# A change to a kernel

A Trainium2 kernel in raw Bass. Each change is traced through the code before it is run; then its result is given, and at the end why.

## The inputs

From the reference program:

~~~python
D_MODEL = 2048
BATCH = 1
SEQ = 256
DEPTH = 2
N_EVEN = (DEPTH + 1) // 2
N_ODD = DEPTH // 2
HEAD_DIM = 128
FOX_HEADS = (D_MODEL // 2) // HEAD_DIM
RET_HEADS = (D_MODEL // 2) // HEAD_DIM
FOX_WIDTH = FOX_HEADS * HEAD_DIM
RET_WIDTH = RET_HEADS * HEAD_DIM
Q_BLOCK = 128
RET_CHUNK = 128
S5_WIDTH = D_MODEL // 2
S5_GROUP = 16
S5_GROUPS = S5_WIDTH // S5_GROUP
S5_STATE = 64
CONV_WIDTH = D_MODEL // 2
CONV_K = 3
MEM_LEN = 256
XA_HEADS = 4
XA_HEAD_DIM = 128
XA_WIDTH = XA_HEADS * XA_HEAD_DIM
D_FF = 4 * D_MODEL
EVEN_IN = 3 * FOX_WIDTH + FOX_HEADS + 4 * RET_WIDTH
ODD_IN = S5_WIDTH + 3 * CONV_WIDTH
MIX_OUT = FOX_WIDTH + RET_WIDTH
EPS = 1e-6
ROPE_BASE = 10000.0
kernel_name = 'hybrid_fox_retnet_s5_shortconv_trunk'
F32 = jnp.float32
~~~

The reference program's inputs, by name, type and shape:

~~~text
x: float32 [1, 256, 2048]
mem: float32 [1, 256, 2048]
norm_mix: float32 [2, 2048]
norm_xattn: float32 [2, 2048]
norm_mlp: float32 [2, 2048]
norm_mem: float32 [2048]
norm_final: float32 [2048]
ab_w_in: float32 [1, 2048, 7176]
ab_b_forget: float32 [1, 8]
ab_w_out: float32 [1, 2048, 2048]
cd_w_in: float32 [1, 2048, 4096]
s5_a_re: float32 [1, 64, 64]
s5_a_im: float32 [1, 64, 64]
s5_b_re: float32 [1, 64, 64, 16]
s5_b_im: float32 [1, 64, 64, 16]
s5_c_re: float32 [1, 64, 16, 64]
s5_c_im: float32 [1, 64, 16, 64]
s5_d: float32 [1, 64, 16]
s5_log_step: float32 [1, 64, 64]
s5_w_glu: float32 [1, 1024, 1024]
conv_w: float32 [1, 3, 1024]
cd_w_out: float32 [1, 2048, 2048]
xa_wq: float32 [2, 2048, 512]
xa_wkv: float32 [2, 2048, 1024]
xa_wo: float32 [2, 512, 2048]
mlp_w1: float32 [2, 2048, 8192]
mlp_w2: float32 [2, 8192, 2048]
~~~

## The kernel

This version passes the check below. Parts that the changes do not touch are left out, as marked.

~~~python
from contextlib import ExitStack
import concourse.bass as bass
import numpy as np
from concourse import mybir
F32 = mybir.dt.float32
F32R = mybir.dt.float32r
BF16 = mybir.dt.bfloat16
I32 = mybir.dt.int32
ACT = mybir.ActivationFunctionType
ALU = mybir.AluOpType
AX = mybir.AxisListType
P = 128
# ... lines 13 to 15 left out
NB = 512
BLOCKS = D // NB
FF = 4 * D
# ... lines 19 to 22 left out
CHUNK = 1024
CHUNKS = FF // CHUNK
G, GC, ST = 64, 16, 64
Q = G // 2
T8 = 8
J = L // T8
GW = T8 * GC
# ... lines 30 to 34 left out
    def at(self, what, plus=0, by=1):
# ... lines 36 to 39 left out
    def bump(self, what, k=1):
        self.n[what] = self.n.get(what, 0) + k
        return self.at(what)
# ... lines 43 to 50 left out
def plan(kind, order=(0, 1, 2, 3), kbase=0):
# ... lines 52 to 66 left out
def trunk(nc, x, mem, norm_mix, norm_xattn, norm_mlp, norm_mem, norm_final, ab_w_in, ab_b_forget,
# ... lines 68 to 71 left out
    with ctx:
        def sb(name, shape, dt=F32):
            return ctx.enter_context(nc.sbuf_tensor(name, shape, dt))
        def sem(name):
            return ctx.enter_context(nc.semaphore(name))
# ... lines 77 to 83 left out
        ident = sb("ident", [P, P])
# ... lines 85 to 99 left out
        def view(at, n, pattern=None, p=P, **sizes):
            assert at + n <= A_SIZE
            a = arena[0:p, at:at + n]
            return a.rearrange(pattern, **sizes) if pattern else a
# ... lines 104 to 108 left out
        s5b = view(4480, 1024, "p (r q c) -> p r q c", r=2, q=Q)
        s5c = view(5504, 1024, "p (r q c) -> p r q c", r=2, q=Q)
        pw = view(6528, 576, "p (r k q) -> p r k q", r=2, k=9)
        pb = view(7104, 512, "p (r k q) -> p r k q", r=2, k=8)
# ... lines 113 to 115 left out
        etab = view(1024, 1024, "p (b q r w) -> p b q r w", b=2, q=2, r=2)
        vtmp = view(2048, 288)
        gtmp = view(2336, 288)
        vtmp2 = view(2624, 288)
        gtmp2 = view(4192, 288)
# ... lines 121 to 128 stand in the diff
        hid = view(0, 1024, "p (b n) -> p b n", b=4)
        rot = view(1024, 1024, "p (t n) -> p t n", t=TOK)
        rtmp = view(2048, 1024, "p (a t h n) -> p a t h n", a=2, t=TOK, h=4)
# ... lines 132 to 139 left out
        fbias = [view(at_, 4 * 384, "p (h n) -> p h n", h=4) for at_ in (1024, 6144)]
# ... lines 141 to 152 left out
        CB = J // T8
# ... lines 154 to 167 left out
        rc = [view(at_, 512) for at_ in (4160, 4672)]
        a8x = view(10432, 512, "p (r k q) -> p r k q", r=2, k=T8)
# ... lines 170 to 172 left out
        a8 = sb("a8", [P, 2, T8, Q])
        onat = view(9408, 1024, "p (t n) -> p t n", t=TOK)
        yy = view(6336, 2048, "p (t n) -> p t n", t=TOK)
        sg = view(4096, 2048, "p (t n) -> p t n", t=TOK)
        gfin = view(6144, 2048)
        fin = view(2048, 4096, "p (t n) -> p t n", t=TOK)
# ... lines 179 to 184 stand in the diff
        uc_d = nc.dram_tensor("uc_d", [G, L, GC], F32, kind="Internal").ap()
        kv_d = nc.dram_tensor("kv_d", [2, P, 1024], F32, kind="Internal").ap()
        t_d = nc.dram_tensor("t_d", [P, G, GW], F32, kind="Internal").ap()
        c_d = nc.dram_tensor("c_d", [8, L], F32, kind="Internal").ap()
        y_d = nc.dram_tensor("y_d", [2, L, Q * GC], F32, kind="Internal").ap()
# ... lines 190 to 198 left out
        at_full = sem("at_full")
        at_free = [sem(f"at_free{b}") for b in range(2)]
# ... lines 201 to 208 left out
        cst = {n: sem(f"ld_{n}") for n in ("id", "cst", "grow", "mrow", "mem", "x", "s5", "ff", "tri", "skip", "gf")}
# ... lines 210 to 221 left out
        t_out = sem("t_out")
        s5_par, s5_sin, s5_lam, s5_inv, s5_pw = (sem(n) for n in (
            "s5_par", "s5_sin", "s5_lam", "s5_inv", "s5_pw"))
# ... lines 225 to 231 stand in the diff
        u_out = sem("u_out")
        uc_in, et_in = ([sem(f"{n}{b}") for b in range(3)] for n in ("uc_in", "et_in"))
        ca_in = [sem(f"ca_in{b}") for b in range(4)]
# ... lines 235 to 243 left out
        par_of = {n: i for i, n in enumerate((
            "lre", "lim", "ls", "step", "k", "r", "e", "mag", "th", "ph", "sin", "cos",
# ... lines 246 to 248 left out
        FW = 1024
        E_COL = {"fq": 0, "fk": FW, "fv": 2 * FW, "rq": 3 * FW + 8, "rk": 4 * FW + 8,
                 "rv": 5 * FW + 8, "rg": 6 * FW + 8}
# ... lines 252 to 267 stand in the diff
        OB = 4 + 14 + 4 + 2 + 4 + 8 * CHUNKS - 1
        block = ctx.enter_context(nc.Block())
        def wait_freed(eng, p, back):
# ... lines 271 to 278 left out
        def table_parts(coef, power, q0, n):
            shape = [P, 2, n, GC]
            cr, ci = (coef[:, r, q0:q0 + 2, :].unsqueeze(2).to_broadcast(shape) for r in range(2))
# ... lines 282 to 287 stand in the diff
            return t[:, i // 2, 2 * (i % 2):2 * (i % 2) + 2]
        def split_weights(t, kind, i):
            v = t[:, i % RING]
            return v.rearrange("p a n -> p (a n)").rearrange("p (k n) -> p k n", k=8) if kind in ("heads", "query") else v
# ... lines 292 to 294 left out
        def _(sp):
            p = Place()
            p.n = {"half": 0, "unit": 0}
            def slab(i, src, first=False):
                if not first:
                    sp.wait_ge(lo_ready, p.at("half", 2 * i + 2 - 8))
                sp.dma_start(raw[:, i], src.rearrange("(k p) n -> p k n", p=P)).then_inc(raw_landed[i], 16)
            def load(kind, w, cols, order=(0, 1, 2, 3), row0=0, first=False, hook=None):
                for i in range(RING):
                    if kind == "query":
                        sp.wait_ge(lo_ready, p.at("half", 2 * i + 2 - 8))
                        for e, (hh, kh) in enumerate(Q_ORDER[2 * i:2 * i + 2]):
                            sp.dma_start(half_weights(raw, kind, 2 * i + e),
                                         w[kh * 1024:(kh + 1) * 1024, hh * P:(hh + 1) * P]
                                         .rearrange("(k p) n -> p k n", p=P)).then_inc(raw_landed[i], 16)
                        continue
                    if kind == "heads":
                        if not first:
                            sp.wait_ge(lo_ready, p.at("half", 2 * i + 2 - 8))
                        sp.dma_start(raw[:, i].rearrange("p a (b n) -> p (a b) n", b=2),
                                     w[(i // 2) * 1024:(i // 2 + 1) * 1024,
# ... lines 316 to 321 stand in the diff
                            sp.wait_ge(lo_ready, p.at("half", 2 * i + 2 - 8))
                        for b in range(2):
                            sp.dma_start(raw[:, i, 2 * b:2 * b + 2], w[i * 256:(i + 1) * 256, b * NB:(b + 1) * NB]
                                         .rearrange("(k p) n -> p k n", p=P)).then_inc(raw_landed[i], 16)
                        continue
                    if kind in ("full", "wide"):
                        c, r = cols[0], order[i] * NB
                    elif kind == "pair":
                        c, r = cols[i % 2], (i // 2) * NB
                    elif kind == "seq":
                        c, r = cols[i // 2], (i % 2) * NB
                    else:
                        c, r = cols[i], 0
                    rows = slice(row0 + r, row0 + r + NB) if isinstance(row0, int) else bass.ds(row0 + r, NB)
                    cc = slice(c, c + NB) if isinstance(c, int) else bass.ds(c, NB)
                    slab(i, w[rows, cc], first)
                    if hook:
# ... lines 339 to 359 stand in the diff
            sp.dma_start(ident[:, :], eye).then_inc(cst["id"], 16)
            for e in range(2):
                sp.dma_start(memt[:, :, e * L:(e + 1) * L], mem[0].rearrange("(t p) n -> p t n", p=P)[
                    :, :, e * L:(e + 1) * L]).then_inc(mem_in[0] if e else mem_first, 16)
                sp.dma_start(raw[:, 0, 2 * e:2 * e + 2], xa_wkv[0][e * L:(e + 1) * L, 0:NB]
                             .rearrange("(k p) n -> p k n", p=P)).then_inc(raw_landed[0] if e else raw_first, 16)
            def small_loads():
                for r0, src in ((MIX, norm_mix), (XAT, norm_xattn), (MLP, norm_mlp)):
                    sp.dma_start(grow[r0:r0 + 32, :], src.rearrange("l (k p) -> (l k) p", p=P))\
                        .then_inc(cst["grow"], 16)
                sp.dma_start(crow[0:24, :], conv_w[0].rearrange("s (k p) -> (s k) p", p=P)).then_inc(cst["grow"], 16)
# ... lines 371 to 377 left out
            for dst, src in ((mask[:, :], causal), (cs[:, :, :, :], rope.rearrange("p (a t n) -> p a t n", a=2, t=TOK)),
                             (bfor[:, :], ab_b_forget[0:1, :].to_broadcast([P, 8]))):
                sp.dma_start(dst, src).then_inc(cst["cst"], 16)
# ... lines 381 to 384 left out
            for n in range(2):
                load("full", xa_wkv[1], [n * NB])
            for name, g in E_UNITS:
                load("full", ab_w_in[0], [E_COL[name] + g * NB])
            for n in range(BLOCKS):
                load("full", ab_w_out[0], [n * NB], order=OUT_ORDER)
            load("query", xa_wq[0], [0])
            load("mixed", xa_wo[0], [n * NB for n in range(4)])
            mlp(0, TAB_CHUNKS)
            def s5_loads(s):
                ks = [k for k in (s - X8_T - 6, s - X8_T - 5) if 0 <= k < 8]
# ... lines 396 to 402 stand in the diff
                        P * k:P * (k + 1)]).then_inc(uc_in[k % 3], 16)
                for k in ks:
                    if k >= 3:
                        sp.wait_ge(at_full, at_before_x + k - 2)
                    sp.dma_start(ETb[k % 3], et_d[:, 4 * k:4 * k + 4]).then_inc(et_in[k % 3], 16)
                for k in (s - Y_T - 4, s - Y_T - 3):
                    if 0 <= k < 16:
                        b = k % 4
                        if k == 0:
                            sp.wait_ge(t_out, 16 * T8)
                            for c in range(2):
                                sp.wait_ge(ca_out[c], 16 * 8)
                            sp.wait_ge(ca_zero, 2)
                        sp.wait_ge(at_full, at_before_y + max(k - 3, 0))
                        for g in range(2):
                            ln = slice(64 * g, 64 * g + 64)
# ... lines 419 to 424 left out
            for o in range(2):
                load("pair", cd_w_out[0], [2 * o * NB, (2 * o + 1) * NB], row0=1024,
                     hook=lambda i, o=o: s5_loads(8 * (8 + o) + 2 * i))
            load("seq", s5_w_glu[0], [0, NB])
            load("pair", cd_w_out[0], [0, NB])
            sp.wait_ge(at_full, at_before_y + 16)
            sp.wait_ge(kv_out, 32)
            sp.dma_start(kvk[:, :, :], kv_d[0].rearrange("p (h n) -> p h n", h=4)).then_inc(kv_in, 16)
            sp.dma_start(kvv[:, :, :], kv_d[1].rearrange("p (t n) -> p t n", t=TOK)).then_inc(kv_in, 16)
# ... lines 434 to 437 left out
            for t in range(TOK):
                sp.wait_ge(fin_ready, t + 1)
                sp.dma_start(out[0][t * P:(t + 1) * P, D // 2:D], fin[:, t, D // 2:D]).then_inc(out_done, 16)
            sp.wait_ge(out_done, 16 * BLOCKS)
        @block.tensor
        def _(pe):
# ... lines 444 to 551 left out
            def open_at():
                n = p.n.setdefault("at", 0)
                if n >= 2:
                    pe.wait_ge(at_free[n % 2], n // 2)
                return at[:, n % 2, :]
            def close_at(last):
                last.then_inc(at_full, 1)
                p.bump("at")
# ... lines 560 to 579 left out
            def s5_rows():
                pe.wait_ge(cst["s5"], 16 * 15)
                bank = open_at()
                close_at(pe.transpose(bank[:, 0:96], s5row[0:96, :], ident[0:96, 0:96]))
                for r in range(2):
                    bank = open_at()
# ... lines 586 to 601 stand in the diff
                        ln = 2 * GC * (2 * r + q)
                        last = mm(bank[ln:ln + 2 * GC, 0:GW], eb[:, b, q, r, :], cz[b][:, q, r, 0:GW])
                close_at(last)
            def s5_params(t):
                if t == ROWS_T:
# ... lines 607 to 615 stand in the diff
                    if i == 5:
                        pe.wait_ge(x_in[u], 16)
                        transpose_block(h[:, :, u * NB:(u + 1) * NB], x_tok, 4 * u)
# ... lines 619 to 636 left out
            def forget_turn():
                n = p.n["at"] - 1
                pe.wait_ge(at_free[n % 2], n // 2 + 1)
# ... lines 640 to 655 left out
            def ret_out(g, hh):
                b = hh % 2
                pe.wait_ge(at_free[decayed[hh][0]], decayed[hh][1])
# ... lines 659 to 835 left out
            def wide_unit(tok, after):
                n0, par_ = p.n["at"], p.n["block"] % 2
                banks = [at[:, (n0 + d) % 2, :] for d in range(2)] + [acc[:, 2 * par_ + d, :] for d in range(2)]
                for i in range(HALVES):
# ... lines 840 to 844 left out
                    for hh, o in enumerate(banks):
                        if i == 0 and hh < 2:
                            pe.wait_ge(at_free[(n0 + hh) % 2], (n0 + hh) // 2)
# ... lines 848 to 856 left out
                        if i == 7 and hh < 3:
                            last.then_inc(at_full if hh < 2 else wide_done, 1)
# ... lines 859 to 892 left out
            def mlp(final, params=None, tables=None):
                apart = TAB_CHUNKS if tables else ()
                trips = CHUNKS - 2 - len(apart)
                def step(first, last, beside=None, t0=0):
                    def u_after(u):
                        def after(i):
                            if first and u == 0:
                                after_pairs(i)
                            if beside:
                                beside(t0 + 8 * u + i)
                        return after
                    if first:
                        wide_unit(x_tok, u_after(0))
                    else:
                        hidden_unit(x_tok, u_after(0))
                    hidden_unit(x_tok, u_after(1))
                    for j in range(4):
                        y_tok[2 * j] = (hid_ready, p.at("hid", j + 1))
                    p.bump("hid", 4)
                    unit("pair", yt, y_tok, u_after(2))
                    def last_after(i):
                        if i == 0:
                            h_block(0, 2)
                        if i == 2:
                            h_block(1, 1)
                    if last and final:
                        final_pair(y_tok)
                    else:
                        unit("pair", yt, y_tok, last_after if last else u_after(3))
# ... lines 922 to 940 left out
            def s5_x(k):
# ... lines 942 to 947 left out
                for q in range(4):
                    for r in range(2):
                        for s in range(2):
                            ln = slice(64 * s, 64 * s + 64)
# ... lines 952 to 1013 left out
        def _(act):
# ... lines 1015 to 1018 left out
            def link(ins):
                steps[0] += 1
                ins.then_inc(act_step, 1)
                act.wait_ge(act_step, steps[0])
# ... lines 1023 to 1062 left out
            def copy_tp(dsts):
                for dst, w in dsts:
                    act.wait_ge(tp_full, p.at("tp", 1))
                    act.activation(dst, tp[:, p.n["tp"] % 2, 0:w], ACT.Copy).then_inc(tp_free[p.n["tp"] % 2], 1)
# ... lines 1067 to 1083 left out
            def at_copy(copies):
                n = p.n["at"]
                act.wait_ge(at_full, n + 1)
                for dst, src in copies(at[:, n % 2, :]):
                    last = act.activation(dst, src, ACT.Copy)
                last.then_inc(at_free[n % 2], 1)
                p.bump("at")
            act.dma_start(mrow[0:16, :], norm_mem.rearrange("(k p) -> k p", p=P)).then_inc(cst["mrow"], 16)
            act.wait_ge(tp_full, 1)
            act.activation(gain[:, MEM:MEM + 16], tp[:, 0, 0:16], ACT.Copy).then_inc(tp_free[0], 1)
# ... lines 1094 to 1096 left out
            def s5_params(t):
                if t == ROWS_T + 3:
                    at_copy(lambda bank: [(par[:, 0:3, :].rearrange("p k q -> p (k q)"), bank[:, 0:96])])
                    for r in range(2):
                        at_copy(lambda bank: [(s5c[:, r].rearrange("p q c -> p (q c)"), bank)])
                if t == SIN_T:
                    act.wait_ge(s5_par, 1)
# ... lines 1104 to 1123 stand in the diff
                for q in range(2):
                    act.dma_start(k_d.rearrange("c (s k q) w -> k q s c w", s=2, q=2)[k, q],
                                  ksb[2 * GC * q:2 * GC * (q + 1), :]).then_inc(k_out, 16)
# ... lines 1127 to 1165 left out
            def softmax_exp(causal, scale=None, row=None):
# ... lines 1167 to 1173 left out
                last.then_inc(*((sm_exp, 1) if causal else (at_free[n % 2], 1)))
# ... lines 1175 to 1177 left out
            def hi_head(kt):
                act.wait_ge(tp_full, p.at("tp", 1))
                act.activation(yt[0][:, kt, :], tp[:, p.n["tp"] % 2, 0:L], ACT.Copy).then_inc(hi_put, 1)
# ... lines 1181 to 1200 left out
            def even_slots(e, i):
                prev = E_UNITS[e - 1] if e else None
                if e == 0 and i == 3:
                    act.wait_ge(half_used, p.at("half"))
                    act.wait_ge(cst["ff"], 16)
                    act.activation(wf2[:, :, 0:8], wff[:, :, 0:8], ACT.Copy).then_inc(ff_hi, 1)
# ... lines 1207 to 1256 left out
            def ro_copy(hh):
                act.wait_ge(tp_full, p.at("tp", 1))
                b = p.n["tp"] % 2
                act.activation(ro[:, :, hh * P:(hh + 1) * P], tp[:, b, 0:L].rearrange("p (t n) -> p t n", t=TOK),
                               ACT.Copy).then_inc(tp_free[b], 1)
# ... lines 1262 to 1333 left out
            def hidden_squares(j, kt0, wide):
                if wide and j == 0:
                    for n in (wide_at[0], wide_at[0] + 1):
                        act.wait_ge(at_free[n % 2], n // 2 + 1)
# ... lines 1338 to 1344 left out
            def mlp(layer, row, next_row, final, params=None, tables=None):
                apart = TAB_CHUNKS if tables else ()
# ... lines 1347 to 1349 left out
                def step(first, last, beside=None, t0=0):
                    def slot_of(u):
                        def slot(i):
                            if beside:
                                beside(t0 + 8 * u + i)
                            if u in (1, 2) and i in (2, 4):
                                hidden_squares(i // 2 - 1, 4 * (u - 1), first and u == 1)
                            if first and u == 0:
                                if i == 1:
                                    hi_parts(xt, 4, MLP + 16 * layer)
                                pair_slots(i, MLP + 16 * layer)
                                if i == 6:
                                    root(row)
                            if last and u == 3:
                                if i == 2:
                                    h_squares(0, 2)
                                if i == 4:
                                    h_squares(1, 1)
                                if not final and i in (3, 5):
                                    hi_parts(xt, 0 if i == 3 else 4, next_row)
                        return slot
                    for u, kind in enumerate(("wide" if first else "heads", "heads", "pair", "pair")):
                        unit(kind, slot_of(u))
# ... lines 1373 to 1389 left out
            def s5_slots(t):
                k = t - 3 - X8_T
                if 0 <= k < 8:
                    act.wait_ge(tp_full, p.at("tp", 1))
                    b = p.n["tp"] % 2
                    act.activation(UT[:, :, 4 * k:4 * k + 4, :], tp[:, b, 0:2 * 4 * J].rearrange(
                        "p (r q j) -> p r q j", q=4, r=2), ACT.Copy).then_inc(tp_free[b], 1)
# ... lines 1397 to 1404 left out
                if 0 <= k < 16:
# ... lines 1406 to 1412 left out
                    act.wait_ge(at_free[n % 2], n // 2 + 1)
                    act.dma_start(y_d.rearrange("s (j i) n -> (s j) i n", i=T8)[
                        :, :, 2 * GC * k:2 * GC * (k + 1)], Yc[:, b]).then_inc(y_out[b], 16)
            def odd_slots(o, i):
# ... lines 1417 to 1434 left out
                if prev and prev[0] == "gb" and i == 5:
                    for b in range(2):
                        act.wait_ge(gb_prod, 2 * prev[1] + b + 1)
                        act.activation(yt[0][:, 8 + 4 * prev[1] + 2 * b:8 + 4 * prev[1] + 2 * b + 2, :],
                                       cv[:, 2 * b:2 * b + 2, :], ACT.Copy).then_inc(hi_put, 1)
# ... lines 1440 to 1447 stand in the diff
            unit("pair", lambda i: odd_slots(8, i))
            def conv_out_slots(i):
# ... lines 1450 to 1457 left out
            unit("pair", conv_out_slots)
# ... lines 1459 to 1497 left out
            for t in range(TOK):
# ... lines 1499 to 1510 left out
                act.activation(hb, hb, ACT.Copy, scale=rstd[:, 7, t:t + 1]).then_inc(fin_act, 1)
# ... lines 1512 to 1514 left out
        def _(dve):
# ... lines 1516 to 1519 left out
            def link(ins):
                steps[0] += 1
                ins.then_inc(dve_step, 1)
                dve.wait_ge(dve_step, steps[0])
            def unit(kind="full", slot=None):
                for i in range(HALVES):
                    dve.wait_ge(hi_ready, p.at("half", i + 1))
                    dve.tensor_tensor(split_weights(wlo, kind, i), half_weights(raw, kind, i),
                                      split_weights(whi, kind, i).bitcast(F32), ALU.subtract).then_inc(lo_ready, 1)
# ... lines 1529 to 1583 left out
                if t == SIN_T - 1:
                    dve.wait_ge(s5_lam, 1)
                    dve.reciprocal(par[:, par_of["t2"], :], par[:, par_of["t1"], :]).then_inc(s5_inv, 1)
# ... lines 1587 to 1593 stand in the diff
                    dve.wait_ge(at_free[n % 2], n // 2 + 1)
                    dve.tensor_tensor(ksb[:, 112:112 + GC], ksb[:, 112:112 + GC], skip[:, k, :],
                                      ALU.add).then_inc(k_sum, 1)
                part = [(k, t - t0) for k, t0 in enumerate(DVE_T) if 0 <= t - t0 < 4]
                if not part:
# ... lines 1599 to 1606 stand in the diff
                    if k == 0:
# ... lines 1608 to 1622 stand in the diff
                    dve.tensor_tensor(t1, cr, pr_, ALU.mult)
                    link(dve.tensor_tensor(t2, ci, pi_, ALU.mult))
                else:
                    if k >= 2:
                        dve.wait_ge(ca_out[b], 16 * (k // 2))
                    dve.tensor_tensor(cz[b][:, :, 0, :].rearrange("p q (i c) -> p q i c", i=9), t1, t2, ALU.add)\
                       .then_inc(s5_re, 1)
# ... lines 1630 to 1649 left out
            def softmax_max(causal, scale=None, row=None, ahead=0):
                n, m = p.n["at"] + ahead, p.bump("sm") - 1
                dve.wait_ge(at_full, n + 1)
                if causal:
# ... lines 1654 to 1660 left out
                    last.then_inc(at_free[n % 2], 1)
                    dve.wait_ge(at_free[n % 2], n // 2 + 1)
# ... lines 1663 to 1673 left out
            def softmax_norm(causal, ahead=0):
                n, m = p.n["at"], p.n["sm"] - 1 - ahead
                dve.wait_ge(*((sm_exp, m + 1) if causal else (at_free[n % 2], n // 2 + 1)))
# ... lines 1677 to 1702 left out
            def decay(g, hh):
                n = p.n["at"]
                dve.wait_ge(at_full, n + 1)
                dve.wait_ge(dec_in[hh % 2], 16 * (2 * g + hh // 2 + 1))
                dve.tensor_tensor(pT[:, hh % 2, 0:L + P], at[:, n % 2, 0:L + P], dec[:, hh % 2, :], ALU.mult)\
                   .then_inc(at_free[n % 2], 1)
# ... lines 1709 to 1721 left out
            def even_slots(e, i):
                prev = E_UNITS[e - 1] if e else None
                two_back = E_UNITS[e - 2] if e >= 2 else None
                if e == 0 and i == 4:
# ... lines 1726 to 1729 left out
                    dve.tensor_tensor(twin[:, :], ident[0:16, 0:8], ident[0:16, 8:16], ALU.add).then_inc(ff_split, 1)
                if e == 1 and i == 1:
                    n = p.n["at"]
                    dve.wait_ge(at_full, n + 1)
                    dve.tensor_reduce(zT16[:, :], at[0:16, n % 2, :].rearrange("p (a n) -> p n a", a=2), AX.X,
                                      ALU.add).then_inc(at_free[n % 2], 1)
# ... lines 1736 to 1741 left out
                if e == 1 and i == 4:
                    p.bump("at")
                    n = p.n["at"]
                    dve.wait_ge(at_full, n + 1)
# ... lines 1746 to 1750 left out
                    last.then_inc(at_free[n % 2], 1)
                    p.bump("at")
                    dve.wait_ge(at_free[n % 2], n // 2 + 1)
                    dve.scalar_tensor_tensor(out=lgt[:, 1], in0=lgt[:, 0], scalar=-1.0, in1=lgt[:, 0],
                                             op0=ALU.mult, op1=ALU.max).then_inc(ff_z, 1)
                if e == 1 and i == 6:
                    dve.wait_ge(ff_act, 1)
                    dve.scalar_tensor_tensor(out=lgt[:, 0], in0=lgt[:, 0], scalar=0.0, in1=lgt[:, 3],
                                             op0=ALU.min, op1=ALU.subtract).then_inc(ff_log, 1)
                if e == 2 and i == 3:
                    n = p.n["at"]
                    dve.wait_ge(at_free[n % 2], n // 2 + 1)
# ... lines 1763 to 1839 left out
            def mlp(layer, m, next_row, final, params=None, tables=None):
                n_wide = p.n["at"]
                p.bump("at", 2)
                def hidden_sum(hh, wide=False):
                    if wide and hh < 2:
                        n = n_wide + hh
                        dve.wait_ge(at_full, n + 1)
                        dve.tensor_reduce(hid[:, hh, :], at[:, n % 2, :].rearrange("p (a n) -> p n a", a=2), AX.X,
                                          ALU.add).then_inc(at_free[n % 2], 1)
# ... lines 1849 to 1851 left out
                    else:
                        dve.wait_ge(half_used, p.at("half", 0 if wide else hh - 3))
# ... lines 1854 to 1858 left out
                def hidden_lo(j, kt0):
                    dve.wait_ge(hid_sq, p.at("hid", 1))
                    k = kt0 + 2 * j
                    dve.tensor_tensor(yt[1][:, k:k + 2, :], hid[:, 2 * j:2 * j + 2, :],
                                      yt[0][:, k:k + 2, :].bitcast(F32), ALU.subtract).then_inc(hid_ready, 1)
                    p.bump("hid")
                apart = TAB_CHUNKS if tables else ()
                trips = CHUNKS - 2 - len(apart)
                def step(first, last, beside=None, t0=0):
                    def slot_of(u):
                        def slot(i):
                            if u in (1, 2):
                                if first and u == 1:
                                    if i == 1:
                                        for hh in range(4):
                                            hidden_sum(hh, True)
                                elif i < 4:
                                    hidden_sum(i)
                                if i in (3, 5):
                                    hidden_lo(i // 2 - 1, 4 * (u - 1))
                            if u == 0 and first:
                                if i == 1:
                                    lo_parts(xt, 4, MLP + 16 * layer)
                                pair_slots(i, MLP + 16 * layer)
                                if i == 6:
                                    mean_square(m)
                                if i == 7:
                                    rms(m, root_count(m))
                                    dve.wait_ge(rstd_ready, m + 1)
                                    link(dve.tensor_tensor(rstd[:, 13 + layer, :], rstd[:, m, :], rstd[:, m, :],
                                                           ALU.mult))
                            elif u == 0:
                                if i == 1:
                                    add_block(2, 2, -2, 13 + layer)
                                if i == 3:
                                    add_block(3, 1, 0, 13 + layer)
                            if u == 3:
                                if i == 1:
                                    add_block(0, 2, -2, 13 + layer)
                                if i == 3:
                                    add_block(1, 1, 0, 13 + layer)
                                if last and not final and i in (4, 6):
                                    lo_parts(xt, 0 if i == 4 else 4, next_row)
                            if beside:
                                beside(t0 + 8 * u + i)
                        return slot
                    for u, kind in enumerate(("wide" if first else "heads", "heads", "pair", "pair")):
                        unit(kind, slot_of(u))
# ... lines 1907 to 1911 left out
                for k in range(len(apart)):
                    step(False, False, tables, 32 * k)
                step(False, True)
            def xq_first(i):
# ... lines 1916 to 1919 left out
                if i == 5:
                    mean_square(2)
                if i == 6:
# ... lines 1923 to 1929 stand in the diff
                    dve.wait_ge(tp_free[(n + b) % 2], (n + b) // 2 + 1)
                for s in range(3):
# ... lines 1932 to 1939 left out
                    link(last)
# ... lines 1941 to 1950 left out
            def scan(m):
                if m == 0:
                    dve.tensor_scalar(a8x[:, 0], a8[:, 1], -1.0, None, ALU.mult)
                    link(dve.tensor_copy(a8x[:, 1], a8[:, 1]))
                    for n in (at_before_x + 6, at_before_x + 7):
                        dve.wait_ge(at_free[n % 2], n // 2 + 1)
                if m < T8 - 1:
                    i = m + 1
                    wide = [P, 2, CB, Q]
# ... lines 1960 to 1962 left out
                else:
                    c = (m - T8 + 1) // 2 + 1
                    r = slice(0, T8 // 2) if (m - T8 + 1) % 2 == 0 else slice(T8 // 2, T8)
                    wide = [P, 2, T8 // 2, Q]
# ... lines 1967 to 2073 left out
        def _(pool):
            steps = [0]
            def link(ins):
                steps[0] += 1
                ins.then_inc(pool_step, 1)
                pool.wait_ge(pool_step, steps[0])
            def tt(o, a, b, op):
                link(pool.tensor_tensor(o, a, b, op))
# ... lines 2082 to 2093 left out
            def load_decay(g, hh):
                n = at_before_ret + 4 * g + hh - 2
                if g or hh >= 2:
                    pool.wait_ge(at_free[n % 2], n // 2 + 1)
# ... lines 2098 to 2135 left out
            def fox_bias(g):
                c3 = c_d[4 * g:4 * g + 4, :].unsqueeze(0)
                pool.dma_start(fbias[g][:, :, 0:P], c3[:, :, 0:P].to_broadcast([P, 4, P])).then_inc(c_in[g], 16)
                pool.dma_start(fbias[g][:, :, P:P + L], c3.to_broadcast([P, 4, L])).then_inc(c_in[g], 16)
# ... lines 2140 to 2163 left out
            for q in range(2):
                for t in range(2):
                    pool.dma_start(skip[2 * GC * q + GC * t:2 * GC * q + GC * (t + 1)], s5_d.rearrange(
                        "a (s k q) c -> q s a k c", s=2, q=2)[q, t].to_broadcast([GC, 16, GC]))\
                        .then_inc(cst["skip"], 16)
            pool.memset(eb, 0.0).then_inc(tab_zero, 1)
# ... lines 2170 to 2176 stand in the diff
                ts(k, v, 1.4426950408889634, 12582912.0, ALU.mult, ALU.add)
                ts(k, k, -12582912.0, None, ALU.add)
                ts(k, k, 128.0, -127.0, ALU.min, ALU.max)
# ... lines 2180 to 2250 left out
            pool.tensor_scalar(pw[:, 1, :, :], pw[:, 1, :, :], -1.0, None, ALU.mult).then_inc(prep_done, 1)
            pool.wait_ge(prep_done, 1)
            for k in range(16):
                b, q0 = k % 2, 2 * k
                if k == 0:
                    link(pool.memset(ksb[:, 0:112], 0.0))
                    eye4 = [ident[0:4 * GC, GC * v:GC * (v + 1)] for v in range(4)]
                    tt(same, eye4[0], eye4[1], ALU.add)
                    tt(same, same, eye4[2], ALU.add)
                    tt(same, same, eye4[3], ALU.add)
                    pool.wait_ge(cst["skip"], 64)
                    tt(skip, skip, same.unsqueeze(1).to_broadcast([4 * GC, 16, GC]), ALU.mult)
# ... lines 2263 to 2276 stand in the diff
                tt(t1, cr, pi_, ALU.mult)
# ... lines 2278 to 2284 stand in the diff
                pool.wait_ge(s5_im, k + 1)
            pool.wait_ge(k_out, 32 * 16)
            for i in range(T8):
                pool.dma_start(t_d[i * GC:(i + 1) * GC], k_d[:, :, 112 - GC * i:240 - GC * i]).then_inc(t_out, 16)
            for g in range(2):
# ... lines 2290 to 2292 left out
                for t in range(TOK):
                    pool.dma_start(uc_d.rearrange("g (t p) c -> t p g c", t=TOK)[
                        t, :, g * Q:(g + 1) * Q, :], onat[:, t, :].rearrange("p (g c) -> p g c", c=GC))\
# ... lines 2296 to 2310 left out
            for b in range(2):
                wait_block(OB + 8 + 4 + 2 + 4 + 2 + 4 + 8 * CHUNKS - 1 - 4 + b)
# ... lines 2313 to 2347 left out
~~~

## The check

Each version is built for the chip and then run in the instruction-level simulator with its race detector on. The run must end, and the outputs must be finite and agree with the reference within bounds. A version can fail by a data race, a semaphore race, a deadlock, NaN or inf, wrong values, a read of memory that it has not written, or a refusal by the build. The simulator fills memory that was never written with NaN and refuses most reads of bytes that still belong to an earlier tile.

## Change 1, to the kernel above

~~~diff
--- before.py
+++ after.py
@@ -121,8 +121,10 @@
         vtmp3 = view(2912, 288)
         ksb = view(3200, 240, p=2 * 2 * GC)
         same = view(3440, GC, p=2 * 2 * GC)
-        skip = view(8192, 256, "p (k c) -> p k c", p=2 * 2 * GC, k=16)
-        ets = view(3680, 512)
+        vlast, glast = (view(at_, 64, "p (a q c) -> p a q c", a=2, q=2) for at_ in (3456, 3520))
+        skip = view(3680, 256, "p (k c) -> p k c", p=2 * 2 * GC, k=16)
+        fac = view(8192, 2048, "p (b f q r w) -> p b f q r w", b=2, f=2, q=2, r=2)
+        fput = [view(8192 + 512 * v, 512) for v in range(3)]
         cz = [view(at_, 576, "p (q r w) -> p q r w", q=2, r=2) for at_ in (7616, 10240)]
         eb = view(10816, 256, "p (b q r w) -> p b q r w", b=2, q=2, r=2)
         nat = view(0, 1024, "p (t n) -> p t n", t=TOK)
@@ -179,6 +181,8 @@
         acc = ctx.enter_context(nc.psum_tensor("acc", [P, 4, NB], F32))
         tp = ctx.enter_context(nc.psum_tensor("tp", [P, 2, NB], F32))
         at = ctx.enter_context(nc.psum_tensor("at", [P, 2, NB], F32))
+        fb_d = nc.dram_tensor("fb_d", [GC, Q, 2, P], F32, kind="Internal").ap()
+        fp_d = nc.dram_tensor("fp_d", [T8, Q, 2, P], F32, kind="Internal").ap()
         et_d = nc.dram_tensor("et_d", [P, Q, 2, GW], F32, kind="Internal").ap()
         ca_d = nc.dram_tensor("ca_d", [P, Q, 2, 144], F32, kind="Internal").ap()
         k_d = nc.dram_tensor("k_d", [GC, G, 240], F32, kind="Internal").ap()
@@ -225,7 +229,9 @@
         s5_re, s5_im = sem("s5_re"), sem("s5_im")
         s5_used = sem("s5_used")
         k_part, k_sum = sem("k_part"), sem("k_sum")
-        et_out, k_out = sem("et_out"), sem("k_out")
+        f_put = sem("f_put")
+        f_out, f_in = sem("f_out"), [sem(f"f_in{b}") for b in range(2)]
+        et_out, k_out = [sem(f"et_out{b}") for b in range(2)], sem("k_out")
         ca_out = [sem(f"ca_out{b}") for b in range(2)]
         prep_done, tab_zero = sem("prep_done"), sem("tab_zero")
         ksb_zero = sem("ksb_zero")
@@ -252,16 +258,18 @@
         O_UNITS = [("u", 0), ("u", 1), ("h", 0), ("gc", 0), ("gb", 0), ("h", 1), ("gc", 1), ("gb", 1)]
         O_COL = {"u": 0, "h": 1024, "gb": 2048, "gc": 3072}
         OUT_ORDER = (2, 3, 0, 1)
-        TAB_CHUNKS = (4, 5, 6)
-        DVE_T = [max(6 * k - 2, 0) for k in range(16)]
-        CHUNK_T = [6 * k + 1 for k in range(16)]
+        TAB_CHUNKS = (3, 4, 5, 6)
+        FACTOR_T, STORE_T = (0, 2, 4), 16
+        DVE_T = [32 + 6 * k - 2 for k in range(16)]
+        CHUNK_T = [32 + 6 * k + 1 for k in range(16)]
         ROWS_T, SIN_T = 8, 29
         X8_T, SCAN_T, Y_T = 25, 39, 53
         SCALE = float(HD) ** -0.5
         at_before_ret = 3
         at_before_rows = at_before_ret + 8 + 8 + 4 + 2
-        at_before_tab = at_before_rows + 3
-        at_before_x = at_before_tab + 2 * 16
+        at_before_factors = at_before_rows + 3
+        at_before_tab = at_before_factors + 3
+        at_before_x = at_before_tab + 16
         at_before_y = at_before_x + 8
         gains_put = [4, 3]
         tp_before_u = 3 + 2 * (4 + 4 + 2 + 8 + 2) + 8 + 16 + 2 * 12 + 8
@@ -282,6 +290,9 @@
             pr_, pi_ = (power[:, r, 0:n, q0:q0 + 2].rearrange("p i q -> p q i").unsqueeze(3).to_broadcast(shape)
                         for r in range(2))
             return cr, ci, pr_, pi_
+        def last_parts(q0):
+            return ([s5b[:, r, q0:q0 + 2, :] for r in range(2)],
+                    [pb[:, r, T8 - 1, q0:q0 + 2].unsqueeze(2).to_broadcast([P, 2, GC]) for r in range(2)])
         def half_weights(t, kind, i):
             if kind in ("heads", "query"):
                 return t[:, i // 2].rearrange("p a n -> p (a n)").rearrange("p (k h n) -> p h k n", k=8, h=2)[:, i % 2]
@@ -316,6 +327,8 @@
                                        slice(cols[0] + (i % 2) * 256, cols[0] + (i % 2 + 1) * 256)
                                        if isinstance(cols[0], int) else bass.ds(cols[0] + (i % 2) * 256, 256)]
                                      .rearrange("(k p) n -> p k n", p=P)).then_inc(raw_landed[i], 16)
+                        if hook:
+                            hook(i)
                         continue
                     if kind == "mixed" and i < 2:
                         if not first:
@@ -339,21 +352,44 @@
                         hook(i)
                 p.bump("half", 8)
                 p.bump("unit")
+            def factor_loads(s):
+                if s == STORE_T:
+                    for a in range(2):
+                        sp.wait_ge(f_put, a + 1)
+                        for t in range(2):
+                            sp.dma_start(fb_d.rearrange("c (v q) r w -> v q c (r w)", q=8)[2 * a + t],
+                                         fput[a][:, 256 * t:256 * (t + 1)]).then_inc(f_out, 16)
+                    sp.wait_ge(f_put, 3)
+                    sp.dma_start(fp_d.rearrange("(h m) q r w -> (m q) h (r w)", h=2), fput[2]).then_inc(f_out, 16)
+                k = (s - 28) // 6
+                if (s - 28) % 6 == 0 and 0 <= k < 16:
+                    if k == 0:
+                        sp.wait_ge(f_out, 16 * 5)
+                    if k >= 2:
+                        sp.wait_ge(s5_re, k - 1)
+                        sp.wait_ge(s5_im, k - 1)
+                    for f, v in enumerate((fb_d, fp_d)):
+                        rows = v[:, 2 * k:2 * k + 2].rearrange("m q r w -> m (q r w)").unsqueeze(1 if f else 0)
+                        sp.dma_start(fac[:, k % 2, f].rearrange("p q r w -> p (q r w)"),
+                                     rows.to_broadcast([T8, GC, 512])).then_inc(f_in[k % 2], 16)
             def mlp(layer, apart=()):
-                def step(c, first=False):
+                def step(c, first=False, t0=None):
                     w1, w2 = mlp_w1[layer], mlp_w2[layer]
-                    load("wide" if first else "heads", w1, [c * CHUNK])
-                    load("heads", w1, [c * CHUNK + NB])
-                    load("pair", w2, [0, NB], row0=c * CHUNK)
-                    load("pair", w2, [2 * NB, 3 * NB], row0=c * CHUNK)
+                    def hook(u):
+                        return None if t0 is None else lambda i: factor_loads(t0 + 8 * u + 2 * i)
+                    load("wide" if first else "heads", w1, [c * CHUNK], hook=hook(0))
+                    load("heads", w1, [c * CHUNK + NB], hook=hook(1))
+                    load("pair", w2, [0, NB], row0=c * CHUNK, hook=hook(2))
+                    load("pair", w2, [2 * NB, 3 * NB], row0=c * CHUNK, hook=hook(3))
                 trips = CHUNKS - 2 - len(apart)
                 step(0, True)
                 with sp.Fori(0, trips) as r:
                     p.enter(r, {"half": 32, "unit": 4})
                     step(r + 1)
                     p.leave(trips)
-                for c in (*apart, CHUNKS - 1):
-                    step(c)
+                for v, c in enumerate(apart):
+                    step(c, t0=32 * v)
+                step(CHUNKS - 1)
             def load_mem(b):
                 sp.dma_start(memt[:, :, b * NB:(b + 1) * NB], mem[0].rearrange("(t p) n -> p t n", p=P)[
                     :, :, b * NB:(b + 1) * NB]).then_inc(mem_in[b], 16)
@@ -396,7 +432,8 @@
                 for k in ks:
                     if k == 0:
                         sp.wait_ge(u_out, 64)
-                        sp.wait_ge(et_out, 16 * 16)
+                        for b in range(2):
+                            sp.wait_ge(et_out[b], 16 * 8)
                     if k >= 3:
                         sp.wait_ge(tp_full, tp_before_u + k - 2)
                     sp.dma_start(Ucb[k % 3], uc_d.rearrange("(s q) (j i) c -> (q j) s (i c)", s=2, i=T8)[
@@ -586,16 +623,21 @@
                     for t in range(4):
                         last = pe.transpose(bank[:, t * P:(t + 1) * P], craw[:, r, t, :], ident[:, :])
                     close_at(last)
+            def s5_factors(v):
+                if v == 0:
+                    assert p.n["at"] == at_before_factors
+                    pe.wait_ge(prep_done, 1)
+                bank = open_at()
+                for t in range(2):
+                    for r in range(2):
+                        block = pb[:, r, 4 * t:4 * t + 4, :] if v == 2 else s5b[:, r, 8 * (2 * v + t):8 * (2 * v + t + 1), :]
+                        last = pe.transpose(bank[:, (2 * t + r) * P:(2 * t + r + 1) * P],
+                                            block.rearrange("p a b -> p (a b)"), ident[:, :])
+                close_at(last)
             def s5_chunk(k):
                 b = k % 2
                 pe.wait_ge(s5_re, k + 1)
                 pe.wait_ge(s5_im, k + 1)
-                bank = open_at()
-                for q in range(2):
-                    for r in range(2):
-                        last = pe.transpose(bank[:, (2 * q + r) * P:(2 * q + r + 1) * P],
-                                            etab[:, b, q, r, :], ident[:, :])
-                close_at(last)
                 bank = open_at()
                 for r in range(2):
                     for q in range(2):
@@ -607,9 +649,10 @@
                     assert p.n["at"] == at_before_rows
                     s5_rows()
             def s5_tables(t):
-                if t == 0:
-                    assert p.n["at"] == at_before_tab
+                if t in FACTOR_T:
+                    s5_factors(FACTOR_T.index(t))
                 if t in CHUNK_T:
+                    assert p.n["at"] == at_before_tab + CHUNK_T.index(t)
                     s5_chunk(CHUNK_T.index(t))
             for u in range(4):
                 def after(i, u=u):
@@ -1104,20 +1147,22 @@
                     act.activation(par[:, par_of["sin"], :], par[:, par_of["th"], :], ACT.Sin)
                     act.activation(par[:, par_of["cos"], :], par[:, par_of["ph"], :], ACT.Sin).then_inc(s5_sin, 1)
             def s5_tables(t):
+                if t - 4 in FACTOR_T:
+                    n = p.n["at"]
+                    act.wait_ge(at_full, n + 1)
+                    act.activation(fput[FACTOR_T.index(t - 4)], at[:, n % 2, :], ACT.Copy).then_inc(f_put, 1)
+                    p.bump("at")
                 if t - 4 not in CHUNK_T:
                     return
                 k = CHUNK_T.index(t - 4)
                 b = k % 2
-                if k:
-                    act.wait_ge(et_out, 16 * k)
-                at_copy(lambda bank: [(ets, bank)])
                 n = p.n["at"]
                 act.wait_ge(*((k_out, 32 * k) if k else (ksb_zero, 1)))
                 act.wait_ge(at_full, n + 1)
                 act.activation(ksb[:, 112:240], at[2 * 2 * GC:P, n % 2, 0:GW], ACT.Copy).then_inc(k_part, 1)
                 p.bump("at")
-                act.wait_ge(at_free[(n - 1) % 2], (n - 1) // 2 + 1)
-                act.dma_start(et_d[:, 2 * k:2 * k + 2].rearrange("p q r w -> p (q r w)"), ets).then_inc(et_out, 16)
+                act.dma_start(et_d[:, 2 * k:2 * k + 2].rearrange("p q r w -> p (q r w)"),
+                              etab[:, b].rearrange("p q r w -> p (q r w)")).then_inc(et_out[b], 16)
                 act.dma_start(ca_d[:, 2 * k:2 * k + 2].rearrange("p q r w -> p (q r w)"),
                               cz[b].rearrange("p q r w -> p (q r w)")).then_inc(ca_out[b], 16)
                 act.wait_ge(k_sum, k + 1)
@@ -1440,8 +1485,8 @@
                         p.bump("his")
                         p.bump("tp")
                 s5_slots(8 * o + i)
-            act.wait_ge(et_out, 16 * 16)
             for b in range(2):
+                act.wait_ge(et_out[b], 16 * 8)
                 act.wait_ge(ca_out[b], 16 * 8)
             for o in range(8):
                 unit("full", lambda i, o=o: odd_slots(o, i))
@@ -1587,7 +1632,7 @@
             def re_tables(t):
                 if t - 4 in CHUNK_T:
                     k = CHUNK_T.index(t - 4)
-                    n = at_before_tab + 2 * k + 1
+                    n = at_before_tab + k
                     dve.wait_ge(k_part, k + 1)
                     dve.tensor_tensor(ksb[:, 112:240], at[0:2 * 2 * GC, n % 2, 0:GW], ksb[:, 112:240],
                                       ALU.add).then_inc(at_free[n % 2], 1)
@@ -1599,8 +1644,7 @@
                     return
                 (k, part), = part
                 b, q0 = k % 2, 2 * k
-                e = etab[:, b, :, 0, :].rearrange("p q (i c) -> p q i c", i=T8)
-                tv = vtmp3[:, 0:2 * GW].rearrange("p (q i c) -> p q i c", q=2, i=T8)
+                e, tv = etab[:, b, :, 0, :], vtmp3[:, 0:2 * P].rearrange("p (q w) -> p q w", q=2)
                 t1 = vtmp2.rearrange("p (q i c) -> p q i c", q=2, i=9)
                 t2 = vtmp.rearrange("p (q i c) -> p q i c", q=2, i=9)
                 if part == 0:
@@ -1608,15 +1652,21 @@
                         dve.wait_ge(prep_done, 1)
                         dve.wait_ge(tab_zero, 1)
                     if k >= 2:
-                        dve.wait_ge(at_full, at_before_tab + 2 * (k - 1))
-                    br, bi, pbr, pbi = table_parts(s5b, pb, q0, T8)
+                        dve.wait_ge(at_full, at_before_tab + k - 1)
+                        dve.wait_ge(et_out[b], 16 * (k // 2))
+                    dve.wait_ge(f_in[b], 32 * (k // 2 + 1))
+                    (br, bi), (pbr, pbi) = ((fac[:, b, f, :, r, :] for r in range(2)) for f in range(2))
                     dve.tensor_tensor(e, br, pbr, ALU.mult)
-                    link(dve.tensor_tensor(tv, bi, pbi, ALU.mult))
+                    dve.tensor_tensor(tv, bi, pbi, ALU.mult)
+                    (br, bi), (pbr, pbi) = last_parts(q0)
+                    dve.tensor_tensor(vlast[:, 0], br, pbr, ALU.mult)
+                    link(dve.tensor_tensor(vlast[:, 1], bi, pbi, ALU.mult))
                 elif part == 1:
-                    link(dve.tensor_tensor(e, e, tv, ALU.subtract))
+                    dve.tensor_tensor(e, e, tv, ALU.subtract)
                     for s in range(2):
                         ln = slice(64 * s, 64 * s + 64)
-                        last = dve.tensor_copy(eb[ln, b, :, 0, s * GC:(s + 1) * GC], e[ln, :, T8 - 1, :])
+                        last = dve.tensor_tensor(eb[ln, b, :, 0, s * GC:(s + 1) * GC], vlast[ln, 0], vlast[ln, 1],
+                                                 ALU.subtract)
                     link(last)
                 elif part == 2:
                     cr, ci, pr_, pi_ = table_parts(s5c, pw, q0, 9)
@@ -1923,7 +1973,7 @@
                     rms(2, root_count(2))
             attention_and_out(0, xq_first, 2, MLP)
             mlp(0, 3, MIX + 16, False, s5_params, re_tables)
-            p.bump("at", 2 * 16)
+            p.bump("at", 3 + 16)
             def convolve(g):
                 n = p.n["tp"]
                 for b in range(2):
@@ -2170,7 +2220,7 @@
             pool.wait_ge(tab_zero, 1)
             T = {n: par[:, i, :] for n, i in par_of.items()}
             X = [ptmp[:, i, :] for i in range(16)]
-            for n in range(at_before_rows, at_before_tab):
+            for n in range(at_before_rows, at_before_factors):
                 pool.wait_ge(at_free[n % 2], n // 2 + 1)
             def exp_into(o, v, tmp):
                 k, r, y, t = tmp
@@ -2263,14 +2313,18 @@
                     pool.memset(gtmp[:, 0:1], 0.0).then_inc(ksb_zero, 1)
                     pool.wait_ge(ksb_zero, 1)
                 if k >= 2:
-                    pool.wait_ge(at_full, at_before_tab + 2 * (k - 1))
+                    pool.wait_ge(at_full, at_before_tab + k - 1)
                     pool.wait_ge(ca_out[b], 16 * (k // 2))
-                e = etab[:, b, :, 1, :].rearrange("p q (i c) -> p q i c", i=T8)
-                br, bi, pbr, pbi = table_parts(s5b, pb, q0, T8)
-                tv = gtmp[:, 0:2 * GW].rearrange("p (q i c) -> p q i c", q=2, i=T8)
+                    pool.wait_ge(et_out[b], 16 * (k // 2))
+                pool.wait_ge(f_in[b], 32 * (k // 2 + 1))
+                e, tv = etab[:, b, :, 1, :], gtmp[:, 0:2 * P].rearrange("p (q w) -> p q w", q=2)
+                (br, bi), (pbr, pbi) = ((fac[:, b, f, :, r, :] for r in range(2)) for f in range(2))
                 tt(e, br, pbi, ALU.mult)
                 tt(tv, bi, pbr, ALU.mult)
                 tt(e, e, tv, ALU.add)
+                (br, bi), (pbr, pbi) = last_parts(q0)
+                tt(glast[:, 0], br, pbi, ALU.mult)
+                tt(glast[:, 1], bi, pbr, ALU.mult)
                 cr, ci, pr_, pi_ = table_parts(s5c, pw, q0, 9)
                 t1 = gtmp2.rearrange("p (q i c) -> p q i c", q=2, i=9)
                 t2 = gtmp.rearrange("p (q i c) -> p q i c", q=2, i=9)
@@ -2278,7 +2332,7 @@
                 tt(t2, ci, pr_, ALU.mult)
                 for s in range(2):
                     ln = slice(64 * s, 64 * s + 64)
-                    link(pool.tensor_copy(eb[ln, b, :, 1, s * GC:(s + 1) * GC], e[ln, :, T8 - 1, :]))
+                    tt(eb[ln, b, :, 1, s * GC:(s + 1) * GC], glast[ln, 0], glast[ln, 1], ALU.add)
                 last = pool.tensor_tensor(cz[b][:, :, 1, :].rearrange("p q (i c) -> p q i c", i=9), t1, t2,
                                           ALU.subtract)
                 last.then_inc(s5_im, 1)
~~~

### Trace

1. The diff, hunk by hunk.
   - Arena: `ets` goes, `skip` moves from 8192 to 3680, and `vlast`, `glast`, `fac` (8192..10240) and `fput` (8192..9728) are new.
   - DRAM: `fb_d` and `fp_d` are new.
   - Semaphores: `f_put`, `f_out` and `f_in[2]` are new, and `et_out` is split in two.
   - Constants: `TAB_CHUNKS` has four entries. `FACTOR_T`, `STORE_T`, `DVE_T`, `CHUNK_T` and the `at_before_*` values are reworked.
   - `last_parts` is new.
   - SP: a hook in "heads", `factor_loads`, the `mlp` hooks, and the `et_out` wait.
   - PE: `s5_factors` is new, and the `s5_chunk` transposes go.
   - ACT: factor copies into `fput`, `etab` stored directly, `et_out[b]` waits.
   - DVE: bank index, factor reads, `vlast`, and the bump `3 + 16`.
   - Pool: the rows wait bound, factor reads, `glast`.

2. Arena sums. `same` ends at 3456, `vlast` is 3456..3520, `glast` is 3520..3584 and `skip` is 3680..3936, below `gtmp2` at 4192. `fac` holds 2·2·2·2·128 = 2048 columns and ends exactly at `cz[1]`, 10240. `fput` lies under `fac`. Does a `fac` load overwrite `fput` while it is still being stored? At k = 0, SP does `sp.wait_ge(f_out, 16 * 5)`. There are four `fb_d` stores plus one `fp_d` store, 80 in all, and only the full count passes. This closes. The early occupant of 3680..3936 is not printed.

3. Shapes. `fput[a]` has partition q·16+c after the transpose of `"p a b -> p (a b)"`, and `fb_d...[2 * a + t]` is [8, 16, 256], in the same order. For v = 2 the partition is m·32+q, and `"(h m) q r w -> (m q) h (r w)"` merges because m steps 32 times the q step. The loads broadcast fb over i with `unsqueeze(0)` and fp over c with `unsqueeze(1)`, so the partition is i·16+c, the layout `et_d` had from the old transpose. The [32, 240] to [2, 16, 240] store of `ksb` into `k_d` already pairs operands of different rank but equal element order. The values agree: re = br·pbr − bi·pbi, im = br·pbi + bi·pbr.

4. Schedule arithmetic. `CHUNKS` = 8192/1024 = 8, so trips = 8 − 2 − 4 = 2, and the loop plus the apart chunks covers 1..6, then 7. Factor loads run at s = 28, 34, ..., 118, all even and below 128, so the hooks reach them. `CHUNK_T` runs 33..123 and ACT's four-slot lag ends at 127. No slot is missed.

5. Reuse of `etab`, `eb` and `fac`. For k = 2, b = 0, DVE waits `at_full` at `at_before_tab + 1` (chunk 0 done) and `et_out[0]` ≥ 16 (store of chunk 0). For k = 15, `et_out[1]` ≥ 112 is seven stores, chunks 1, 3, ..., 13. `f_in[b]` gets 32 per trip, and a refill for k waits `s5_re` and `s5_im` ≥ k − 1, so chunk k − 2 is finished with it. These orders hold.

6. DVE without the middle link: `e = e - tv` is not read again by DVE. Its next reader is the ACT store, behind `at_full` of the chunk, which PE raises after `s5_re`, set two parts later. `vlast` is read only after the link at the end of part 0. Nothing is open here.

7. Counter bases. `at_before_rows` = 3+8+8+4+2 = 25. Rows use 25, 26, 27. `at_before_factors` = 28, so factors use 28, 29, 30; `at_before_tab` = 31, `at_before_x` = 47. DVE's bump 19 = 47 − 28 agrees.

8. Now the PSUM slots. `open_at` reads `if n >= 2: pe.wait_ge(at_free[n % 2], n // 2)`, so opening use n needs one increment from each earlier use of the same parity. `close_at` raises `at_full` and bumps n. The question is who raises `at_free` for the factor uses.

9. The consumer added on ACT is
   `act.activation(fput[FACTOR_T.index(t - 4)], at[:, n % 2, :], ACT.Copy).then_inc(f_put, 1)` followed by `p.bump("at")`.
   It raises `f_put`, not `at_free`. The old path for transposes was `at_copy`, whose end is `last.then_inc(at_free[n % 2], 1)`; the factor copy does not go through it.

10. Could another engine supply the increment? In the whole diff, the only `at_free` increment among the table lines is DVE's `ALU.add).then_inc(at_free[n % 2], 1)` with `n = at_before_tab + k`, one per chunk from use 31 on. SP's waits on `f_put` lead to `f_out` only. Pool's loop now ends at `at_before_factors` and only waits. No line gives an increment for 28, 29 or 30.

11. Running PE by hand:
    - v = 0, n = 28: needs `at_free[0]` ≥ 14. Even uses 0..26 are 14 uses, all freed; Pool's own preparation waits for 26's free at 26//2+1 = 14. It passes.
    - v = 1, n = 29: needs `at_free[1]` ≥ 14, from odd uses 1..27. It passes.
    - v = 2, n = 30: needs `at_free[0]` ≥ 15. The fifteenth can come only from use 28, which raised `f_put`. The value stays at 14.
    PE stops at t = 4 of the first apart chunk.

12. Could a surplus free from earlier uses reach 15? Printed consumers free each use once, and waits such as `dve.wait_ge(at_free[n % 2], n // 2 + 1)` just after a use count on an exact tally. Pool's `n // 2 + 1` waits for rows likewise. A surplus would make these waits early in the passing version.

13. Could a later event release PE? The next even increment would come from DVE adding chunk 1 (use 32), which needs PE to run `s5_chunk` after this wait on its own queue. `f_put` stops at 2, so SP blocks on `sp.wait_ge(f_put, 3)` at s = 16. ACT waits for `at_full` of use 30, and DVE and Pool wait for `f_in`. Every engine ends up waiting on PE, and no branch avoids it.

14. Weighing. The layout, DMA order and buffer reuse trace clean on the printed lines. The unseen early user of 3680..3936 is only a possibility. The missing `at_free` increment at use 28 is met on every schedule, before the third factor transpose, so the forecast is a hang, with PE stuck on `at_free[0]` ≥ 15.

Verdict before the run: it deadlocks (chance of passing: 4 in 100).

### Result

The version deadlocked.

~~~text
DeadlockException: Deadlock detected!
simulate(): machine quiescent with 64 timeline(s) still parked — deadlock:
  core 0 I-13371: parked on SemWait { wait: SyncWait { sync_type: semaphore, id: 118, ant_name: Some("at_full"), wait_mode: sem_ge_imm, wait_value: Some(31), wait_reg: None }, receive_overhead_ns: 8 }
  core 0 I-16222: parked on SemWait { wait: SyncWait { sync_type: semaphore, id: 110, ant_name: Some("hi_ready"), wait_mode: sem_ge_imm, wait_value: Some(298), wait_reg: None }, receive_overhead_ns: 7 }
[cut]
~~~

## Trying a fix

Steps 9 to 11 found it. `at_full` ≥ 31 is ACT's wait for use 30, the third factor transpose, which PE cannot open. `hi_ready` ≥ 298 is a weight wait; the rest is cut. All three factor uses need a free, and `at_copy` supplies it.

~~~diff
--- before.py
+++ after.py
@@ -230,5 +230,4 @@
         s5_used = sem("s5_used")
         k_part, k_sum = sem("k_part"), sem("k_sum")
-        f_put = sem("f_put")
         f_out, f_in = sem("f_out"), [sem(f"f_in{b}") for b in range(2)]
         et_out, k_out = [sem(f"et_out{b}") for b in range(2)], sem("k_out")
@@ -356,9 +355,11 @@
                 if s == STORE_T:
                     for a in range(2):
-                        sp.wait_ge(f_put, a + 1)
+                        n = at_before_factors + a
+                        sp.wait_ge(at_free[n % 2], n // 2 + 1)
                         for t in range(2):
                             sp.dma_start(fb_d.rearrange("c (v q) r w -> v q c (r w)", q=8)[2 * a + t],
                                          fput[a][:, 256 * t:256 * (t + 1)]).then_inc(f_out, 16)
-                    sp.wait_ge(f_put, 3)
+                    n = at_before_factors + 2
+                    sp.wait_ge(at_free[n % 2], n // 2 + 1)
                     sp.dma_start(fp_d.rearrange("(h m) q r w -> (m q) h (r w)", h=2), fput[2]).then_inc(f_out, 16)
                 k = (s - 28) // 6
@@ -1149,8 +1150,5 @@
             def s5_tables(t):
                 if t - 4 in FACTOR_T:
-                    n = p.n["at"]
-                    act.wait_ge(at_full, n + 1)
-                    act.activation(fput[FACTOR_T.index(t - 4)], at[:, n % 2, :], ACT.Copy).then_inc(f_put, 1)
-                    p.bump("at")
+                    at_copy(lambda bank: [(fput[FACTOR_T.index(t - 4)], bank)])
                 if t - 4 not in CHUNK_T:
                     return
~~~

Each factor copy now frees its bank, so uses 30, 31 and 32 can open. SP learns of the copies from `at_free[0]` ≥ 15, `at_free[1]` ≥ 15 and `at_free[0]` ≥ 16; later increments come only after PE has waited for the counted ones, so these waits do not race. The count 47 at `at_before_x` stands. The risk left is a fault hidden until now, chiefly an early user of the new places of `skip` or `fput`. Chance of passing: 72 in 100.

The patched version passed the check.

The pass confirms the cause and settles, for the simulator, the forecast's doubt over early users of the places of `skip` and `fput`; the patched version was not run on a chip. The patch cures the fault: the three missing frees now exist. SP waits for the same three copies as before, so it gives up no part of the change. Dropping `f_put` was not tested alone.

## Why change 1 failed

The rule comes from the code: `open_at` counts one `at_free` increment for each earlier use of the same parity, so every use that a later use of the same parity follows has to raise it once, whatever other semaphore its reader raises. Before the change the transposes left through `at_copy(lambda bank: [(ets, bank)])`, which did that. By the code PE's wait can never be met on a chip either, so a chip would hang (not run).

The trace in hindsight. Steps 9 to 11 decided it.

Step 13 is false in two places. "DVE and Pool wait for `f_in`": DVE first reaches `f_in` at t = 30, but ACT stops at t = 8, so DVE stops earlier, likely on the message's `hi_ready` ≥ 298. "SP blocks on `sp.wait_ge(f_put, 3)` at s = 16": if 298 is the tenth half of the first apart chunk, as is likely, SP's slab there first waits for `lo_ready` at that tenth half (16+2−8), before its hook, and DVE never raises it.

Step 12 rested partly on left-out consumers. Step 2's doubt over the early user of 3680..3936 is settled for the simulator by the passing version. No second fault showed.

To carry over. When the reader of a rotating buffer signals a new semaphore, check that the buffer's own free count is still raised once for each use that a later opener counts, and run the opener's threshold to the first use that needs the missing increment.
